# A change to a kernel

A Trainium2 kernel in Tile. Each change is traced through the code before it is run; then its result is given, and at the end why.

## The inputs

From the reference program:

~~~python
D_MODEL = 1024
BATCH = 1
SEQ = 1024
DEPTH = 1
PLE_DIM = 256
D_FF = 2816
EPS = 1e-6
GLA_HEADS = 4
GLA_DK = 128
GLA_DV = 256
GLA_LOWRANK = 16
GLA_TAU = 16.0
GLA_CHUNK = 64
DSA_HEADS = 8
DSA_LATENT = 128
IDX_HEADS = 8
IDX_DIM = 64
TOPK_MAX = 256
Q_BLOCK = 128
REL_BUCKETS = 32
REL_MAX_DIST = 128
IN_SIZES = (
    GLA_HEADS * GLA_DK,
    GLA_HEADS * GLA_DK,
    GLA_HEADS * GLA_DV,
    GLA_HEADS * GLA_DV,
    GLA_LOWRANK,
    DSA_HEADS * DSA_LATENT,
    DSA_LATENT,
    IDX_HEADS * IDX_DIM,
    IDX_DIM,
    IDX_HEADS,
    2 * D_MODEL,
)
D_IN = sum(IN_SIZES)
kernel_name = "gla_dsa_parallel_hybrid_macaron"
_drawn_inputs = setup_inputs
def setup_inputs(seed: int = 0) -> dict:
    key = jax.random.key(seed)
    ks = jax.random.split(key, 24)
    L, D, F = DEPTH, D_MODEL, D_FF
    def dense(k, shape, fan_in):
        return jax.random.normal(k, shape, jnp.float32) * (fan_in ** -0.5)
    def gain(k, shape):
        return 1.0 + 0.05 * jax.random.normal(k, shape, jnp.float32)
    return {
        "x": jax.random.normal(ks[0], (BATCH, SEQ, D), jnp.float32),
        "p": jax.random.normal(ks[1], (DEPTH, BATCH, SEQ, PLE_DIM), jnp.float32),
        "ffn1_norm": gain(ks[2], (L, D)),
        "ffn1_w_in": dense(ks[3], (L, D, 2 * F), D),
        "ffn1_w_out": dense(ks[4], (L, F, D), F),
        "mix_norm": gain(ks[5], (L, D)),
        "mix_w_in": dense(ks[6], (L, D, D_IN), D),
        "gla_alpha_w": dense(ks[7], (L, GLA_LOWRANK, GLA_HEADS * GLA_DK), GLA_LOWRANK),
        "gla_alpha_b": 0.1 * jax.random.normal(ks[8], (L, GLA_HEADS * GLA_DK), jnp.float32),
        "gla_out_norm": gain(ks[9], (L, GLA_HEADS * GLA_DV)),
        "gla_w_out": dense(ks[10], (L, GLA_HEADS * GLA_DV, D), GLA_HEADS * GLA_DV),
        "ckv_norm": gain(ks[11], (L, DSA_LATENT)),
        "dsa_w_out": dense(ks[12], (L, DSA_HEADS * DSA_LATENT, D), DSA_HEADS * DSA_LATENT),
        "rel_bias": 0.5 * jax.random.normal(ks[13], (REL_BUCKETS, DSA_HEADS), jnp.float32),
        "mix_w_out": dense(ks[14], (L, D, D), D),
        "ffn2_norm": gain(ks[15], (L, D)),
        "ffn2_w_in": dense(ks[16], (L, D, 2 * F), D),
        "ffn2_w_out": dense(ks[17], (L, F, D), F),
        "ple_norm": gain(ks[18], (L, D)),
        "ple_w_gate": dense(ks[19], (L, D, D), D),
        "ple_w_proj": dense(ks[20], (L, PLE_DIM, D), PLE_DIM),
        "final_norm": gain(ks[21], (D,)),
    }
def setup_inputs(seed=0):
    import zlib
    import numpy as np
    out = dict(_drawn_inputs(seed))
    spreads = {}
    factors = {'gla_alpha_b': 4.714,
     'gla_out_norm': 11.206,
     'ckv_norm': 8.0,
     'ffn2_norm': 3.299,
     'ple_norm': 55.328}
    for name, (base, spread) in spreads.items():
        noise = np.random.default_rng([zlib.crc32(name.encode()), seed]).standard_normal(out[name].shape)
        drawn = base * np.exp(spread * noise) if base else spread * noise
        out[name] = __import__('jax').numpy.asarray(drawn.astype(out[name].dtype))
    for name, factor in factors.items():
        out[name] = (out[name] * factor).astype(out[name].dtype)
    return out
~~~

## The kernel

This version passes the check below. Parts that the changes do not touch are left out, as marked.

~~~python
import collections
import math
from contextlib import ExitStack
import numpy as np
import concourse.bass as bass
import concourse.tile as tile
from concourse import mybir
F32 = mybir.dt.float32
FR = mybir.dt.float32r
U8 = mybir.dt.uint8
I32 = mybir.dt.int32
AF = mybir.ActivationFunctionType
ALU = mybir.AluOpType
AX = mybir.AxisListType
NOSYNC = mybir.DependencyInfo(mybir.DependencyClass.NoSync, mybir.DependencyReason.DATA)
PSUM = bass.MemoryType.PSUM
DRAM = bass.MemoryType.DRAM
P = 128
T = 1024
KD = 8
NF = 22
KP = KD // 2
FP = NF // 2
WINDOWS = ((0, 4), (4, 8), (8, 11))
ORDER = (0, 1, 2, 3, 4, 5, 6, 7)
AHEAD = 4
EPS = 1e-6
TOPK_PACE = 7.0
LAT_SHARE = 0.99
H = 4
LEVELS = (1, 2, 4, 8, 16, 32, 64)
AH = 8
SCALE = 128.0 ** -0.5
LOW31 = 2 ** 31 - 1
TINY = 2.0 ** -126
SIGNED = 6
TOPK_ROUND = 5.0
FUTURE = -2.0e38
NEG = -1.0e30
SEVEN = (1, 5, 6, 3, 7, 2, 4)
BLOCKS = ((1, 1), (1, 2), (2, 1), (2, 2))
BANK = {1: 0, 6: 0, 7: 0, 4: 0, 5: 1, 3: 1, 2: 2}
G1, GM, G2, GP, GF, GO = (8 * i for i in range(6))
GAB, GCK, NG = 48, 52, 53
MISC, IQ, DKV, GQ, GK, GV, DQ, GR, GT = 0, 1, 5, 6, 10, 14, 22, 30, 38
def F(ap):
    return ap.bitcast(F32)
class Layer:
    def __init__(self, tc, a):
        self.tc, self.nc, self.a = tc, tc.nc, a
        self.pe = None
        self.te, self.ve, self.ac, self.pl = (_InOrder(tc, getattr(tc.nc, e)) for e in ("tensor", "vector", "scalar", "gpsimd"))
    def pool(self, name, bufs=1, side=None, space=None):
        kw = {}
        if space is not None:
            kw["space"] = space
        if space is not DRAM:
            kw["reuse_waits"] = "tile"
        if side is not None:
            kw["side"] = side
        cm = self.tc.tile_pool(name=name, bufs=bufs, **kw)
        return cm
    def unit(self, pool, tag, name, dtype=F32, bufs=None, shape=(P, T)):
        kw = {} if bufs is None else {"bufs": bufs}
        return pool.tile(list(shape), dtype, tag=tag, name=name, **kw)
    def banks(self, **tags):
        if self.pe is not None:
            self.pe.close()
        self.pe = ExitStack()
        self.pp = self.pe.enter_context(self.pool("ps" + "".join(tags), space=PSUM))
        self.tags = tags
        self.turn = {"d": 0, "s": 0}
    def psum(self, shape, dtype, tag=None, name=None):
        if tag in self.tags:
            return self.pp.tile(shape, dtype, tag=tag, name=name, bufs=self.tags[tag])
        more = {"d": "e", "s": "t"}[tag]
        own = {"d": 2, "s": 1}[tag]
        n = own + self.tags.get(more, 0)
        i = self.turn[tag]
        self.turn[tag] = (i + 1) % n
        if i < own:
            return self.pg.tile(shape, dtype, tag=tag, name=name, bufs=own)
        return self.pp.tile(shape, dtype, tag=more, name=name, bufs=self.tags[more])
    def raw(self, src, kt, small=None):
        if small is not None:
            raw = small.tile([P, kt * P], F32, tag="m", name="wr")
        else:
            raw = self.wp.tile([P, kt * P], F32, tag="wr", name="wr", bufs=4)
        self.nc.sync.dma_start(raw, src)
        return raw
    def weight(self, src, kt, small=None, ac=None, eng=None, raw=None):
        nc = self.nc
        if raw is None:
            raw = self.raw(src, kt, small)
        if small is not None:
            wh, wl = (small.tile([P, kt * P], FR, tag="m", name=n) for n in ("wh", "wl"))
        else:
            wh, wl = (self.wp.tile([P, kt * P], FR, tag="w", name=n, bufs=5) for n in ("wh", "wl"))
        (ac or nc.scalar).activation(wh, raw, AF.Copy)
        (eng or self.weng).tensor_tensor(wl, raw, F(wh), op=ALU.subtract)
        return wh, wl
    def dense(self, src, kt, xs, w=None, halves=(0, 1), te=None, mid=None, order=None):
        te = te or self.nc.tensor
        wh, wl = w or self.weight(src, kt)
        ps = {h: self.psum([P, 512], F32, tag="d", name="pd") for h in halves}
        for i, k in enumerate(order or range(kt)):
            self.column(te, ps, (wh, wl), k, xs[k], i == 0, i == kt - 1)
            if mid is not None and i == kt - 3:
                next(mid, None)
        return [(slice(h * 512, h * 512 + 512), ps[h]) for h in halves]
    def column(self, te, ps, w, k, x, first, last):
        (wh, wl), (xh, xl) = w, x
        ks = slice(k * P, (k + 1) * P)
        for ww, moving in ((wh, (xh, xl)), (wl, (xh,))):
            for h in ps:
                for v in moving:
                    te.matmul(ps[h], ww[:, ks], v[:, h * 512:h * 512 + 512],
                              start=first and ww is wh and v is xh, stop=last and ww is wl)
    def split(self, src, pool, tag, gain=None, ac=None, eng=None):
        ac, eng = ac or self.nc.scalar, eng or self.nc.vector
        xh = pool.tile([P, T], FR, tag=tag, name="xh")
        xl = pool.tile([P, T], FR, tag=tag, name="xl")
        if gain is None:
            ac.activation(xh, src, AF.Copy)
            eng.tensor_tensor(xl, src, F(xh), op=ALU.subtract)
        else:
            g = self.gains[:, gain:gain + 1]
            ac.activation(xh, src, AF.Copy, scale=g)
            eng.scalar_tensor_tensor(xl, src, g, F(xh), op0=ALU.mult, op1=ALU.subtract)
        return xh, xl
    def rfactor(self, ss, n, out, direct=True, c0=0, c1=8):
        for _ in self.rsteps(ss, n, out, self.nc.tensor, direct, c0, c1):
            pass
    def rsteps(self, ss, n, out, te, direct=True, c0=0, c1=8):
        nc = self.nc
        nb = c1 - c0
        r = self.rp.tile([P, 8], F32, tag="r8", name="r8", bufs=2)[:, :nb]
# ... lines 138 to 155 left out
        rt = self.rp.tile([P, P], F32, tag="rt", name="rt", bufs=1)
        nc.vector.tensor_copy(rt[:nb, :], pt[:nb, :P])
        row = self.dr.tile([nb, P], F32, name="d_r")
        nc.sync.dma_start(row, rt[:nb, :])
        w = row[:, :]
        nc.sync.dma_start(out[:, c0 * P:c1 * P], bass.AP(w.tensor, w.offset, [[0, P], [1, nb * P]]))
    def products(self, a, w, plain):
        jobs = [_Job(a[w + "i"][f], KP, f < plain) for f in range(NF)]
        for wi, (k0, k1) in enumerate(WINDOWS):
            jobs += [_Job(a[f"{w}o{wi}"][n], k1 - k0) for n in range(KP)]
        return jobs
    def start(self, jobs):
        self.jobs = jobs
        self.loaded, self.ready, self.todo = 0, [], collections.defaultdict(list)
        self.next = (0, 0)
        self.load7()
    def load7(self):
        if self.loaded < len(self.jobs):
            j = self.jobs[self.loaded]
            self.loaded += 1
            for r, row in enumerate(((2, 1), (1, 1))):
                t = self.wp.tile([P, 1024], F32, tag="wr", name="wr", bufs=4)
                self.nc.sync.dma_start(t[:, :2 * j.n], j.src[r])
                for c in range(2):
                    j.blk[row[0], c + 1] = t[:, c * j.n:(c + 1) * j.n]
            j.w = {1: j.blk[1, 1], 2: j.blk[1, 2], 4: j.blk[2, 2], 7: j.blk[2, 1]}
    def sums7(self, job, step, eng=None):
        if job >= len(self.jobs):
            return
        j = self.jobs[job]
        p, x, y, op = (
            (5, (2, 1), (2, 2), ALU.add), (6, 5, (1, 1), ALU.subtract),
            (3, (1, 2), 6, ALU.subtract), (7, (1, 1), (2, 1), ALU.subtract))[step]
        x, y = (j.blk[v] if isinstance(v, tuple) else j.w[v] for v in (x, y))
        if p != 7:
            j.w[p] = self.wsp.tile([P, 512], F32, tag="ws", name="ws")[:, :j.n]
        (eng or self.pl).tensor_tensor(j.w[p], x, y, op=op)
    def headrest(self, src, n):
        w = self.wp.tile([P, 2, 512], FR, tag="w", name="w", bufs=5)
        self.ac.activation(w[:, 0, :n], src, AF.Copy)
        self.ve.tensor_tensor(w[:, 1, :n], src, F(w[:, 0, :n]), op=ALU.subtract)
        return w
    def split7(self):
        job, q = self.next
        if job < len(self.jobs):
            j = self.jobs[job]
            self.ready.append(self.headrest(j.blk[BLOCKS[q]] if j.plain else j.w[SEVEN[q]], j.n))
            self.next = (job, q + 1) if q < (3 if j.plain else 6) else (job + 1, 0)
    def seven(self, job):
        j, ps = self.jobs[job], {}
        for q, p in enumerate(SEVEN):
            at = BANK[p]
            new = at not in ps
            if new:
                ps[at] = self.psum([P, 512], F32, tag="d", name="pd")
            w = self.ready.pop(0)
            for i in range(j.n // P):
                x = j.ops[p][i]
                for ww, half in ((0, 0), (0, 1), (1, 0)):
                    self.te.matmul(ps[at], w[:, ww, i * P:(i + 1) * P], x[:, half * 512:half * 512 + 512],
                                   start=new and i == 0 and ww == 0 and half == 0,
                                   stop=(i + 1) * P == j.n and ww == 1, skip_group_check=True)
            j.done(p, ps[at])
            self.split7()
            if q < 4:
                self.sums7(job + 1, q, self.ve if job in self.crowded else None)
            if q == 3:
                self.load7()
            for f in self.todo.pop((job, q), []):
                f()
            yield q
    def later(self, job, q, f):
        self.todo[job + q // 7, q % 7].append(f)
    def head(self, src, pool, tag, gain=None):
        o = pool.tile([P, T], FR, tag=tag, name="xo")
        if gain is None:
            self.ac.activation(o[:, :512], src, AF.Copy)
        else:
            self.ac.activation(o[:, :512], src, AF.Copy, scale=gain)
        return o
    def rest(self, o, src, gain=None):
        if gain is None:
            self.ve.tensor_tensor(o[:, 512:], src, F(o[:, :512]), op=ALU.subtract)
        else:
            self.ve.scalar_tensor_tensor(o[:, 512:], src, gain, F(o[:, :512]), op0=ALU.mult, op1=ALU.subtract)
    def part(self, src, pool, tag):
        o = self.head(src, pool, tag)
        self.rest(o, src)
        return o
    def ffn(self, x, square, R, rs, gain2, d, keep, pool, hp, xa, follow, beside=None):
        nc = self.nc
        plain = sum(j.plain for j in self.jobs)
        lo, hi = slice(0, 512), slice(512, 1024)
        self.crowded = (NF - 1, NF)
        place = x.place
        def m(name="m"):
            return pool.tile([P, 512], F32, tag="m", name=name)
        if plain:
            for _ in range(4):
                self.split7()
            for j in range(KD):
                x.tile(j)
            for j in range(KD):
                square(j, x.hs[j])
            self.split7()
            self.split7()
            self.load7()
            x.sums(5)
# ... lines 264 to 268 left out
        H = [None] * KD
        hid, ts, sp = d["hid"], d["ts"], d["sp"]
        def source(p, j):
            t, h = {1: (hid[2 * j], lo), 2: (hid[2 * j + 1], lo), 3: (hid[2 * j + 1], hi), 5: (ts[2 * j], lo),
                    4: (ts[2 * j], hi), 6: (ts[2 * j + 1], lo), 7: (ts[2 * j + 1], hi)}[p]
            return t[:, h]
        def feed(wi):
# ... lines 276 to 278 left out
            def ask():
                while todo and len(asked) < 6:
                    p, i = todo.pop(0)
                    t = None
                    if wi or p not in (5, 6):
                        t = m("b")
                        nc.sync.dma_start(t, source(p, k0 + i))
                    asked.append((t, p, i))
            ask()
            yield 0
            for c in range(n):
                ask()
                t, p, i = asked.pop(0)
                if t is None:
                    pl, tag = place(p)
                    ops[wi][p][i] = o = pl.tile([P, T], FR, tag=tag, name="xo")
# ... lines 295 to 298 left out
        def bring(n):
            for j in (2 * n, 2 * n + 1):
                H[j] = hp.tile([P, T], F32, tag="h", name="hr")
                nc.sync.dma_start(H[j], (keep or self.a["xT"])[j])
        us = {}
        def sums(f):
            b1, b2 = us.pop(f - 1), us.pop(f)
            def apart(p, src):
                if f < 2 * WINDOWS[0][1]:
                    xh, xl = (pool.tile([P, 512], FR, tag="m", name="m") for _ in range(2))
                    self.ac.activation(xh, src, AF.Copy)
                    self.ve.tensor_tensor(xl, src, F(xh), op=ALU.subtract)
                    for h, t in ((lo, xh), (hi, xl)):
                        nc.sync.dma_start(sp[f - 1 + p - 5][:, h], F(t))
            ta, tb = (hp.tile([P, T], F32, tag="h", name="ts") for _ in range(2))
            self.later(f + 1, 2, lambda: (
                self.ve.tensor_tensor(ta[:, lo], b1[:, hi], b1[:, lo], op=ALU.subtract),
                self.pl.tensor_tensor(tb[:, hi], b2[:, hi], b1[:, hi], op=ALU.subtract)))
            self.later(f + 1, 4, lambda: self.ve.tensor_tensor(tb[:, lo], b2[:, hi], ta[:, lo], op=ALU.subtract))
            self.later(f + 1, 5, lambda: (
                self.pl.tensor_tensor(ta[:, hi], b2[:, lo], tb[:, lo], op=ALU.subtract),
                nc.sync.dma_start(ts[f - 1], ta), nc.sync.dma_start(ts[f], tb)))
            self.later(f + 1, 3, lambda: apart(5, ta[:, lo]))
            self.later(f + 1, 5, lambda: apart(6, tb[:, lo]))
        def hidden(f):
            g = pool.tile([P, T], F32, tag="t", name="g")
            u = us[f] = hp.tile([P, T], F32, tag="h", name="u")
            tt = self.ve.tensor_tensor
            def times_r(t, h):
                (self.ve if f in self.crowded else self.pl).tensor_tensor(t, t, R[:, h], op=ALU.mult)
            def final(A):
                self.ve.scalar_tensor_tensor(u[:, lo], A, 0.5, g[:, lo], op0=ALU.mult, op1=ALU.mult)
                nc.sync.dma_start(hid[f], u)
                if f % 2:
                    sums(f)
            def done(p, ps):
                if p in (1, 5, 6):
                    t, h = {1: (g, lo), 5: (u, hi), 6: (g, hi)}[p]
                    self.ac.activation(t[:, h], ps, AF.Copy)
                elif p == 7:
                    tt(u[:, hi], u[:, hi], ps, op=ALU.add)
                    self.ac.activation(g[:, hi], g[:, hi], AF.Silu)
                    times_r(g[:, hi], hi)
                elif p == 4:
                    self.ve.scalar_tensor_tensor(u[:, hi], u[:, hi], 0.5, g[:, hi], op0=ALU.mult, op1=ALU.mult)
                    self.ac.activation(g[:, lo], g[:, lo], AF.Silu)
                    times_r(g[:, lo], lo)
                    self.later(f + 1, 1, lambda: final(ps))
                else:
                    h = lo if p == 2 else hi
                    tt(g[:, h], g[:, h], ps, op=ALU.add)
                    tt(g[:, h], g[:, h], R[:, h], op=ALU.mult)
            return done
        def added(n, begin):
            def done(p, ps):
                i, h = {1: (0, lo), 5: (1, hi), 6: (0, hi), 3: (0, hi), 7: (1, hi), 2: (0, lo), 4: (1, lo)}[p]
                if begin and p == 1:
                    for x in (2 * n, 2 * n + 1):
                        H[x] = hp.tile([P, T], F32, tag="h", name="hr")
                t = H[2 * n + i][:, h]
                if begin and p in (1, 5, 6, 4):
                    self.ac.activation(t, ps, AF.Copy)
                else:
                    self.ve.tensor_tensor(t, t, ps, op=ALU.add)
            return done
        def late(x, h):
            t = m()
            nc.sync.dma_start(t, (keep or self.a["xT"])[x][:, h])
            self.later(NF + 2, 2 * x + (h is hi), lambda: self.ve.tensor_tensor(H[x][:, h], H[x][:, h], t, op=ALU.add))
        for f in range(plain, NF):
            self.jobs[f].ops = x.xs
        for wi in range(len(WINDOWS)):
            for n in range(KP):
                j = self.jobs[NF + wi * KP + n]
                j.ops, j.done = ops[wi], added(n, wi == 0 and n == 0)
        pps, ws = [], []
        def matmuls(f, kp, i, a, h, first, last):
            w, o, ps = ws[f][2 * a + i], x.alone[2 * kp + i, h], pps[f][a, h]
            ks = slice(kp * P, (kp + 1) * P)
            for ww, v in ((0, 0), (0, 512), (1, 0)):
                self.te.matmul(ps, w[:, ww, ks], o[:, v:v + 512], start=first and ww == 0 and v == 0,
                               stop=last and ww == 1)
        def evacuate(f):
            g = pool.tile([P, T], F32, tag="t", name="g")
            u = us[f] = (pool.tile([P, T], F32, tag="t", name="u") if f + 1 < plain else
                         hp.tile([P, T], F32, tag="h", name="u"))
            for a, t in enumerate((g, u)):
                for h in (lo, hi):
                    self.ve.tensor_tensor(t[:, h], pps[f][a, h.start], R[:, h], op=ALU.mult)
            self.ac.activation(g, g, AF.Silu)
            self.ve.scalar_tensor_tensor(u, u, 0.5, g, op0=ALU.mult, op1=ALU.mult)
            nc.sync.dma_start(hid[f], u)
            if f % 2:
                sums(f)
        if plain:
            pps.append({(a, h): self.psum([P, 512], F32, tag="d", name="pd") for a in range(2) for h in (0, 512)})
            ws.append([self.ready.pop(0) for _ in BLOCKS])
            for kp in range(KP):
                for a, i in ((a, i) for a in range(2) for i in range(2)) if kp == KP - 1 else \
                        ((a, i) for i in range(2) for a in range(2)):
                    for h in (0, 512):
                        matmuls(0, kp, i, a, h, kp == 0 and i == 0, kp == KP - 1 and i == 1)
            pps.append({})
            ws.append([self.ready.pop(0) for _ in BLOCKS])
            for a, h in ((0, 0), (0, 512), (1, 0), (1, 512)):
                if (a, h) == (1, 0):
                    next(rs, None)
                elif (a, h) == (0, 512):
                    next(rs)
                    x.sums(6)
                elif (a, h) == (1, 512):
                    evacuate(0)
                pps[1][a, h] = self.psum([P, 512], F32, tag="d", name="pd")
                for kp in range(KP):
                    for i in range(2):
                        matmuls(1, kp, i, a, h, kp == 0 and i == 0, kp == KP - 1 and i == 1)
            self.sums7(plain, 0, self.ve)
            self.split7()
            self.sums7(plain, 1, self.ve)
            self.sums7(plain, 2, self.ve)
            self.split7()
            self.split7()
            x.sums(7)
            self.sums7(plain, 3, self.ve)
            self.split7()
            self.later(plain, 1, lambda: evacuate(1))
        else:
            for q in (1, 2):
                self.later(plain, q, lambda: next(rs, None))
        self.later(plain, 0, lambda: x.sums(4))
        for q in (1, 2):
            self.later(plain, q, lambda q=q: x.rests(4, (2 * q - 2, 2 * q - 1)))
        feeds, made, turn = None, 0, 0
        follow, raws, xn = list(follow), [], None
        for job in range(plain, len(self.jobs)):
            if job < NF:
                self.jobs[job].done = hidden(job)
            out = job - NF
            last = job == len(self.jobs) - 1
            if out + 1 in (0, KP, 2 * KP):
                wi = (out + 1) // KP
                made, turn = 0, 0
                total, freed = 7 * (WINDOWS[wi][1] - WINDOWS[wi][0]), self.jobs[job].n // P
            if out == 2 * KP:
                square, Rn, rsn = self.squares(pool)
                xn = [None] * KD
            def take(*js):
                for j in js:
                    xn[j] = self.split(H[j], xa, "x", gain2 + j, self.ac, self.ve)
            for q in self.seven(job):
                if feeds is not None and out + 1 not in (-1, KP - 1, 2 * KP - 1):
                    turn += 1
                    while made < min(total, -(-total * turn // 13), freed * turn):
                        made = next(feeds)
                    if made == total:
                        feeds = None
                if out + 2 in (0, KP, 2 * KP) and q == 5:
                    feeds = feed((out + 2) // KP)
                    next(feeds)
                if 0 <= out < KP - 1 and q == 2:
                    bring(out + 1)
                if out == 1 and q in (3, 5):
                    for h in (lo, hi):
                        late(q // 4, h)
                if out > 2 * KP and q in (2, 4):
                    j = 2 * (out - 2 * KP - 1) + (q == 4)
                    square(j, H[j])
                    if j < 2:
                        take(j)
                if last:
                    if q < len(follow):
                        raws.append(self.raw(follow[q], KD))
# ... lines 471 to 478 left out
    def squares(self, tpool):
        ss = self.unit(self.rp, "ss", "ss", bufs=1)
        R = self.unit(self.rp, "R", "R", bufs=1)
        def square(j, h, tpool=tpool):
            if j == 0:
                self.ac.activation(ss, h, AF.Square)
            else:
                sq = self.unit(tpool, "t", "sq")
                self.ac.activation(sq, h, AF.Square)
                self.ve.tensor_tensor(ss, ss, sq, op=ALU.add)
        return square, R, self.rsteps(ss, T, R, self.te)
    def run(self):
# ... lines 491 to 498 left out
        for nm, n in (("h", 8), ("q", 4), ("k", 4), ("v", 8), ("sgr", 8), ("dq", 8), ("gate", 16),
                      ("og", 16), ("od", 16), ("hid", NF), ("h2", KD)):
            d[nm] = [dr.tile([P, T], F32, name=f"d_{nm}{i}") for i in range(n)]
        d["sp"] = [dr.tile([P, T], F32, name=f"d_sp{i}") for i in range(2 * KP)]
        d["ts"] = [dr.tile([P, T], F32, name=f"d_ts{i}") for i in range(NF)]
        d["dkv"] = dr.tile([P, T], F32, name="d_dkv")
        d["bias"] = dr.tile([P, AH, 256], F32, name="d_bias")
        d["rel"] = dr.tile([AH, 384], F32, name="d_rel")
# ... lines 507 to 510 left out
        xp = ex.enter_context(self.pool("x", bufs=16, side="right"))
        ef = ExitStack()
        hp = _Tagged(ef.enter_context(self.pool("h1")), {"h": 8})
        fp = self.wsp = _Tagged(ef.enter_context(self.pool("f1")), {"xb": 12, "t": 3, "m": 7, "ws": 3})
        self.gains = cp.tile([P, NG], F32, name="gains")
        nc.sync.dma_start(self.gains, a["gains"])
        self.first = []
# ... lines 518 to 524 left out
        self.ident = cp.tile([P, P], F32, name="ident")
        nc.sync.dma_start(self.ident, a["consts"][:, 0:128])
        self.ones = cp.tile([P, P], F32, name="ones")
        nc.vector.memset(self.ones, 1.0)
        self.mhalf = cp.tile([P, 16], F32, name="mhalf")
        nc.vector.memset(self.mhalf, -0.5)
        x = _Operands(self, hs, G1, True, lambda p: (xp, "x") if p < 5 else (fp, "xb"))
        hs, xs, R, rs = self.ffn(x, *self.squares(fp), GM, d, None, fp, hp, xp, (a["wm"][MISC], a["wm"][IQ]))
        for j in range(KD):
            nc.sync.dma_start(d["h"][j], hs[j])
# ... lines 535 to 539 left out
        mv = em.enter_context(self.pool("mv"))
        self.mixer_in(xs, (R, rs), d, mk, mv)
        self.banks(qk=3, pv=1, t=1)
        ea = ExitStack()
        at = ea.enter_context(self.pool("at"))
        gates = self.project([(GT + i, d["gate"][i], AF.Sigmoid) for i in range(16)], xs, R, mv)
        self.weave(self.latent(d, mk, at), gates, LAT_SHARE)
        ea.close()
# ... lines 548 to 552 left out
        ex = ExitStack()
        xp = ex.enter_context(self.pool("x2", bufs=16, side="right"))
        ey = ExitStack()
        yp = ey.enter_context(self.pool("y", bufs=16))
        hp = _Tagged(ey.enter_context(self.pool("h2")), {"h": 8})
        em = ExitStack()
        mg = _Tagged(em.enter_context(self.pool("mg")), {"t": 3})
        hs = [None] * KD
        fp = None
        x = _Operands(self, hs, G2, False, lambda p: (yp, "x") if p in (1, 2, 3, 5) else (fp, "xb"))
        square, R, rs = self.squares(mg)
        last = self.mixer_out(d, mg, xp, yp, hp, x, square)
        em.close()
        ex.close()
        ef = ExitStack()
        fp = self.wsp = _Tagged(ef.enter_context(self.pool("f2")), {"xb": 12, "t": 3, "m": 7, "ws": 3})
        self.start(self.products(a, "w2", 0))
        self.load7()
        self.sums7(0, 0, self.ve)
        self.split7()
        self.sums7(0, 1, self.ve)
        self.split7()
        x.sums(6, range(3))
        self.sums7(0, 2, self.ve)
        self.split7()
        x.sums(7, range(3))
        last()
        square(KD - 1, hs[KD - 1], fp)
        x.sums(6, (3,))
        x.tile(KD - 1)
        self.sums7(0, 3, self.ve)
        self.split7()
        x.sums(7, (3,))
        pxs = []
        def embedding():
            for j in range(2):
                pj = self.unit(fp, "t", "pj")
                nc.sync.dma_start(pj, a["pT"][j])
                pxs.append(self.split(pj, fp, "xb"))
        hs, xs, R, rs = self.ffn(x, square, R, rs, GP, d, d["h2"], fp, hp, yp, (a["wpg"][0], a["wpg"][1]), embedding)
        ss = self.unit(fp, "xb", "ss")
        Rf = self.unit(fp, "xb", "Rf")
        for half in range(2):
            cs = slice(half * 512, half * 512 + 512)
            def gate(n):
                return self.dense(a["wpg"][n], KD, xs, halves=(half,))[0][1]
            def proj(n, te=None):
                return self.dense(None, 2, pxs, w=self.weight(a["wpp"][n], 2, fp), halves=(half,), te=te)[0][1]
            done = []
            if half == 0:
                ws = [self.first.pop(0) for _ in range(2)]
                pgs = [{0: self.psum([P, 512], F32, tag="d", name="pd")} for _ in ws]
                for i, k in enumerate(ORDER[:6]):
                    self.column(self.te, pgs[0], ws[0], k, xs[k], i == 0, False)
                pps = [proj(0, self.te)]
                for i, k in enumerate(ORDER[:6]):
                    self.column(self.te, pgs[1], ws[1], k, xs[k], i == 0, False)
                pps.append(proj(1, self.te))
                for n in range(2):
                    for k in ORDER[6:]:
                        self.column(self.te, pgs[n], ws[n], k, xs[k], False, k == ORDER[-1])
                next(rs)
                pps.append(proj(2, self.te))
                pgs.append({0: self.dense(a["wpg"][2], KD, xs, halves=(0,), te=self.te, mid=rs)[0][1]})
                done = [(pp, pg[0]) for pp, pg in zip(pps, pgs)]
            for n in range(KD):
                pg, pp = done.pop(0)[::-1] if done else (gate(n), proj(n))
                t = self.unit(fp, "t", "t1")
                g, y = t[:, :512], t[:, 512:]
# ... lines 622 to 641 left out
        es.close()
    def weave(self, first, second, share):
        c1 = c2 = 0.0
        while True:
# ... lines 646 to 655 left out
        for _ in second:
            pass
    def mixer_in(self, xs, R, d, mk, mv):
        nc, a = self.nc, self.a
        wm = a["wm"]
        R, rs = R
        cm = mk.tile([P, P], F32, name="cm")
        nc.sync.dma_start(cm, a["consts"][:, 256:384])
        self.m1 = mk.tile([P, 256], F32, name="m1")
# ... lines 665 to 669 left out
        def proj(i, **kw):
            return self.dense(wm[i], KD, xs, **kw)
        first = [proj(MISC, te=self.te, w=self.first.pop(0), order=ORDER)]
        next(rs)
        first.append(proj(IQ, te=self.te, w=self.first.pop(0), mid=rs))
        self.weng = nc.vector
        self.misc = misc = mi.tile([P, T], F32, name="misc")
        for hs, pm in first[0]:
            nc.vector.tensor_tensor(misc[:, hs], pm, R[:, hs], op=ALU.mult)
        zero = mv.tile([P, T], F32, tag="ev", name="zero", bufs=2)
        nc.vector.memset(zero, 0.0)
        kst = mx.tile([P, T], FR, name="kst")
        kz0 = mx.tile([P, T], FR, name="kz0")
        kz1 = mx.tile([P, T], FR, name="kz1")
        klo = mx.tile([P, T], FR, tag="rl", name="klo", bufs=2)
# ... lines 685 to 692 left out
        iw = mx.tile([P, 8, 8], F32, name="iw")
        sc = [None, None] + [mk.tile([P, (b + 1) * P], F32, name=f"sc{b}") for b in range(2, 8)]
        self.sc = sc
        def index_query(n):
            q = mv.tile([P, T], F32, tag="ev", name="iq", bufs=2)
            for hs, pq in proj(IQ + n) if n else first[1]:
                nc.vector.tensor_tensor(q[:, hs], pq, R[:, hs], op=ALU.mult)
            qh = [mx.tile([P, T], FR, tag="qh", name="qh", bufs=4) for _ in range(2)]
            ql = mx.tile([P, T], FR, tag="ql", name="ql", bufs=2)
# ... lines 702 to 708 left out
        def index_score(n, qh, ql):
            for b in range(2, 8):
                nk = (b + 1) * P
                bs = slice(b * P, (b + 1) * P)
                for i in range(2):
# ... lines 714 to 722 left out
                    r = mx.tile([P, T], F32, tag="rl", name="relu", bufs=2)
# ... lines 724 to 741 left out
        dkv = mv.tile([P, T], F32, tag="ev", name="dkv", bufs=2)
# ... lines 743 to 757 left out
        for t, _ in enumerate(self.project(todo, xs, R, mv)):
# ... lines 759 to 766 left out
        for _ in rounds:
            pass
        eg.close()
    def topk(self, sc, cm, mv):
# ... lines 771 to 773 left out
        def small(name, dtype=F32):
            return mv.tile([P, 6], dtype, name=f"k_{name}")
# ... lines 776 to 778 left out
        junk = [mv.tile([P, T], U8, name=f"k_junk{i}") for i in range(2)]
# ... lines 780 to 786 left out
        ve = _InOrder(self.tc, nc.vector)
# ... lines 788 to 800 left out
        def update(bit, signed):
            c = slice(SIGNED - 2, 6) if signed else slice(0, SIGNED - 2)
            ve.tensor_tensor(t[:, c], s[:, c], thr[:, c], op=ALU.is_ge)
            ve.tensor_scalar(inc[:, c], t[:, c], -2.0 ** 31 if bit == 31 else 2.0 ** bit, None, op0=ALU.mult)
            ve.tensor_tensor(key[:, c], key[:, c], inc[:, c], op=ALU.bitwise_or)
            if bit == 31:
                ve.tensor_scalar(flip[:, c], key[:, c], 31, None, op0=ALU.arith_shift_right)
                ve.tensor_scalar(flip[:, c], flip[:, c], LOW31, None, op0=ALU.bitwise_xor)
                ve.tensor_scalar(flip[:, c], flip[:, c], LOW31 if signed else -2 ** 31, None,
                                 op0=ALU.bitwise_and if signed else ALU.bitwise_or)
# ... lines 811 to 846 left out
        for b in bl:
            n, c = (b + 1) * P, slice(b - 2, b - 1)
            le = junk[:, :n]
            eq, cum = (mv.tile([P, T], F32, tag="ev", name=nm, bufs=2)[:, :n] for nm in ("eq", "cum"))
# ... lines 851 to 858 left out
    def project(self, todo, xs, R, mv):
        nc = self.nc
        for w, dst, kind in todo:
            z = mv.tile([P, T], F32, tag="ev", name="z", bufs=2)
# ... lines 863 to 871 left out
    def gla(self, d, gp):
        nc, a = self.nc, self.a
        c8 = "p (c t) -> p c t"
        lm = gp.tile([P, len(LEVELS), 64], U8, name="lm")
        lf = gp.tile([P, len(LEVELS) * 64], F32, tag="A", name="lf", bufs=1)
        nc.sync.dma_start(lf, a["consts"][:, 1024:])
        nc.vector.tensor_copy(lm, lf.rearrange("p (l t) -> p l t", t=64))
        aw = gp.tile([P, H * P], F32, name="aw")
        nc.sync.dma_start(aw, a["alpha_w"])
        BUFS = {"e": 3, "X": 2, "o": 2}
        def u(tag, shape=(P, T), dtype=F32):
            return gp.tile(list(shape), dtype, tag=tag, name=f"g_{tag}", bufs=BUFS.get(tag, 1))
        def quarters(n=P):
            for g in range(2):
                yield slice(g * 4, g * 4 + 4), self.psum([P, 4, n], F32, tag="s", name="pq"), range(4 * g, 4 * g + 4)
        for h in range(H):
# ... lines 888 to 905 left out
            V = u("V", shape=(P, 8, 256))
# ... lines 907 to 914 left out
            A = u("A", shape=(P, 8, P))
# ... lines 916 to 921 left out
            for li, m in enumerate(LEVELS):
                nn = T // (2 * m)
                v3 = lambda t: t.rearrange("p (n j) -> p n j", j=2 * m)
                E, X = u("e"), u("X")
# ... lines 926 to 944 left out
            dec = gp.tile([P, 8], F32, tag="dec", name="dec", bufs=2)
# ... lines 946 to 960 left out
            S = u("S", shape=(P, 8, 256))
# ... lines 962 to 1005 left out
    def latent(self, d, mk, at):
        nc, a = self.nc, self.a
        BUFS = {"l": 5, "pt": 4, "q": 4, "ct": 2}
        def u(tag, shape=(P, T), dtype=F32):
            return at.tile(list(shape), dtype, tag=tag, name=f"a_{tag}", bufs=BUFS.get(tag, 1))
# ... lines 1011 to 1014 left out
        J = u("l")[:, :P]
# ... lines 1016 to 1021 left out
        X = u("pt", shape=(P, 4, 256))
# ... lines 1023 to 1042 left out
        ckh = at.tile([P, 8, P], FR, name="ckh")
        ckl = at.tile([P, 8, P], FR, name="ckl")
# ... lines 1045 to 1053 left out
        for pair in range(AH // 2):
            qs = []
            bias = at.tile([P, 2, 256], F32, tag="bias", name="bias", bufs=2)
# ... lines 1057 to 1061 left out
            for b in range(8):
# ... lines 1063 to 1066 left out
                for i in range(2):
# ... lines 1068 to 1077 left out
                    nm = at.tile([P, 256], F32, tag="nm", name="nm", bufs=4)
# ... lines 1079 to 1082 left out
                    st = at.tile([P, 6], F32, tag="st", name="st", bufs=4)
# ... lines 1084 to 1106 left out
                for s0 in range(0, b + 1, 4):
                    s1 = min(s0 + 4, b + 1)
                    ph = u("pt", shape=(P, 4, 256), dtype=FR)
                    pl = u("pt", shape=(P, 4, 256), dtype=FR)
                    for s in range(s0, s1, 2):
                        e = min(s + 2, s1) - s
# ... lines 1113 to 1116 left out
                        src = pt[:, :e].rearrange("p a b c -> p a (b c)")
                        xs = slice(s - s0, s - s0 + e)
                        nc.scalar.activation(ph[:, xs, :], src, AF.Copy)
                        nc.vector.tensor_tensor(pl[:, xs, :], src, F(ph[:, xs, :]), op=ALU.subtract)
                    for s in range(s0, s1):
                        x = s - s0
# ... lines 1123 to 1125 left out
                oh = at.tile([P, 256], FR, tag="oh", name="oh", bufs=2)
                ol = at.tile([P, 256], FR, tag="ol", name="ol", bufs=2)
# ... lines 1128 to 1134 left out
    def reload(self, src, pool):
        nc = self.nc
        xs = []
        for j in range(KD):
            xh = pool.tile([P, T], FR, tag="x", name="xh")
            xl = pool.tile([P, T], FR, tag="x", name="xl")
            nc.sync.dma_start(F(xh), src[2 * j])
            nc.sync.dma_start(F(xl), src[2 * j + 1])
            xs.append((xh, xl))
        return xs
    def mixer_out(self, d, mg, xp, yp, hp, x, square):
        nc, a = self.nc, self.a
        xs, ys, hs = [], [], x.hs
        ogs = self.reload(d["og"], xp)
        for n in range(KD):
            g = mg.tile([P, T], F32, tag="t", name="g")
            nc.sync.dma_start(g, d["gate"][n])
            y = hp.tile([P, T], F32, tag="h", name=f"y{n}")
            for h_, py in self.dense(a["wgo"][n], KD, ogs):
                nc.vector.tensor_tensor(y[:, h_], py, g[:, h_], op=ALU.mult)
            ys.append(y)
        ods = self.reload(d["od"], yp)
        for n in range(KD):
            g = mg.tile([P, T], F32, tag="t", name="g")
            nc.sync.dma_start(g, d["gate"][8 + n])
            y = ys[n]
            for h_, py in self.dense(a["wdo"][n], KD, ods):
                nc.vector.tensor_tensor(g[:, h_], py, g[:, h_], op=ALU.mult)
            nc.gpsimd.tensor_tensor(y, y, g, op=ALU.add)
            xs.append(self.split(y, xp, "x"))
        for n in range(KD):
            h = hs[n] = hp.tile([P, T], F32, tag="h", name=f"hm{n}")
            nc.sync.dma_start(h, d["h"][n])
            pss = self.dense(a["wmo"][n], KD, xs)
            def add(n=n, h=h, pss=pss):
                for h_, py in pss:
                    self.ve.tensor_tensor(h[:, h_], py, h[:, h_], op=ALU.add)
                nc.sync.dma_start(d["h2"][n], h)
            if n == KD - 1:
                return add
            add()
            square(n, h)
            x.tile(n)
            if n % 2 == 0:
                x.sums(5, (n // 2,))
                x.scaled((n // 2,))
class _InOrder:
    def __init__(self, tc, eng):
        self.tc, self.eng, self.last = tc, eng, None
    def __getattr__(self, name):
        def call(*args, **kw):
            ins = getattr(self.eng, name)(*args, **kw)
            if self.last is not None:
                self.tc.add_manual_dep(ins.ins, self.last, NOSYNC, reason="program order")
            self.last = ins.ins.name
            return ins
        return call
class _Job:
    def __init__(self, src, kps, plain=False):
        self.src, self.n, self.blk, self.plain = src, kps * P, {}, plain
class _Operands:
    def __init__(self, layer, hs, gain, plain, place):
        self.k, self.hs, self.plain, self.place = layer, hs, plain, place
        self.xs = {p: [None] * KP for p in SEVEN}
        self.alone, self.at = {}, {}
        self.gains = [layer.gains[:, gain + j:gain + j + 1] for j in range(KD)]
    def tile(self, j):
        lo, hi = slice(0, 512), slice(512, 1024)
        k, h, g = self.k, self.hs[j], self.gains[j]
        two = ([(1, lo)] + [(0, hi)] * self.plain) if j % 2 == 0 else [(3, hi), (2, lo)]
        os = [k.head(h[:, c], *self.place(p), g) for p, c in two]
        for (p, c), o in zip(two, os):
            k.rest(o, h[:, c], g)
            self.alone[j, c.start] = o
            if p:
                self.xs[p][j // 2] = o
    def scaled(self, kps=range(KP)):
        for c in (slice(0, 512), slice(512, 1024)):
            for kp in kps:
                t = self.hs[2 * kp][:, c]
                self.k.ac.activation(t, t, AF.Copy, scale=self.gains[2 * kp])
    def sums(self, p, kps=range(KP)):
        lo, hi = slice(0, 512), slice(512, 1024)
        for kp in kps:
            y1, y2 = self.hs[2 * kp], self.hs[2 * kp + 1]
            if p == 5:
                self.at[p, kp] = o = y1[:, lo]
                self.k.ve.tensor_tensor(o, y1[:, hi], o, op=ALU.subtract)
            else:
                self.at[p, kp] = o = {6: y1[:, lo], 7: y1[:, hi], 4: y2[:, lo]}[p]
                self.k.ve.scalar_tensor_tensor(o, y2[:, lo] if p == 4 else y2[:, hi], self.gains[2 * kp + 1],
                                               y1[:, hi] if p == 7 else y1[:, lo], op0=ALU.mult, op1=ALU.subtract)
        for kp in kps:
            self.xs[p][kp] = self.k.head(self.at[p, kp], *self.place(p), self.gains[2 * kp] if p == 5 else None)
        if p != 4:
            self.rests(p, kps)
    def rests(self, p, kps=range(KP)):
        for kp in kps:
            self.k.rest(self.xs[p][kp], self.at[p, kp], self.gains[2 * kp] if p == 5 else None)
class _Tagged:
    def __init__(self, pool, bufs):
        self.p, self.b = pool, bufs
    def tile(self, shape, dtype, tag=None, name=None, bufs=None):
        return self.p.tile(shape, dtype, tag=tag, name=name, bufs=bufs or self.b.get(tag, 1))
def _bucket(dist):
    d = np.maximum(dist, 0)
    ratio = np.maximum(d, 1).astype(np.float32) / np.float32(16)
    large = 16 + (np.log(ratio) / np.float32(math.log(8.0)) * np.float32(16)).astype(np.int32)
    return np.where(d < 16, d, np.minimum(large, 31))
def _consts():
# ... lines 1245 to 1251 left out
    for j in range(256):
        b = int(_bucket(np.array(255 - j)))
        c[b, 640 + j] += r
        c[31, 640 + j] -= r
    for l, m in enumerate(LEVELS):
        node, up = i // (2 * m), (i % (2 * m)) >= m
        c[:, 1024 + l * 64:1024 + (l + 1) * 64] = ((node[:, None] == node[None, :]) & (~up[:, None]))[:, up]
    return c
def _tiles(w, n):
    kt = w.shape[0] // P
    return np.ascontiguousarray(w.reshape(kt, P, n, P).transpose(2, 1, 0, 3).reshape(n, P, kt * P))
def _blocks(w, kp, n, pairs):
    w = w.reshape(kp, 2, P, 2, n, P) if pairs == "far" else w.reshape(kp, 2, P, n, 2, P).transpose(0, 1, 2, 4, 3, 5)
    w = w.transpose(4, 3, 2, 1, 0, 5)[:, ::-1]
    return np.ascontiguousarray(w).reshape(n, 2, P, 2 * kp * P)
def _cols(v):
    return v.reshape(-1, P).T
# ... lines 1269 to 1297 left out
def kernel(**inputs):
# ... lines 1299 to 1302 left out
    aps = {n: nc.dram_tensor(n, v.shape, mybir.dt.from_np(v.dtype), kind="ExternalInput").ap()
           for n, v in arrays.items()}
    aps["out"] = nc.dram_tensor("out", (KD, P, T), F32, kind="ExternalOutput").ap()
# ... lines 1306 to 1311 left out
~~~

## The check

Each version is built for the chip and then run in the instruction-level simulator with its race detector on. The run must end, and the outputs must be finite and agree with the reference within bounds. A version can fail by a data race, a semaphore race, a deadlock, NaN or inf, wrong values, a read of memory that it has not written, or a refusal by the build. The simulator fills memory that was never written with NaN and refuses most reads of bytes that still belong to an earlier tile. Tile gives a tile its slot at its first write; tiles of one tag take their slots in the order in which the code first writes them, while other ready work may be reordered; a deadlock over slots is found when the kernel is built.

## Change 1, to the kernel above

~~~diff
--- before.py
+++ after.py
@@ -217,9 +217,10 @@
                                    stop=(i + 1) * P == j.n and ww == 1, skip_group_check=True)
             j.done(p, ps[at])
             self.split7()
-            if q < 4:
-                self.sums7(job + 1, q, self.ve if job in self.crowded else None)
-            if q == 3:
+            step = q - 3 if job == 0 else q
+            if 0 <= step < 4:
+                self.sums7(job + 1, step, self.ve if job in self.crowded else None)
+            if step == 3:
                 self.load7()
             for f in self.todo.pop((job, q), []):
                 f()
@@ -348,7 +349,16 @@
                     h = lo if p == 2 else hi
                     tt(g[:, h], g[:, h], ps, op=ALU.add)
                     tt(g[:, h], g[:, h], R[:, h], op=ALU.mult)
-            return done
+            def first(p, ps):
+                if p == 3:
+                    held.append(ps)
+                    return
+                if p == 7:
+                    next(rs, None)
+                    done(3, held.pop())
+                done(p, ps)
+            held = []
+            return done if f or plain else first
         def added(n, begin):
             def done(p, ps):
                 i, h = {1: (0, lo), 5: (1, hi), 6: (0, hi), 3: (0, hi), 7: (1, hi), 2: (0, lo), 4: (1, lo)}[p]
@@ -422,12 +432,15 @@
             self.sums7(plain, 3, self.ve)
             self.split7()
             self.later(plain, 1, lambda: evacuate(1))
+            self.later(plain, 0, lambda: x.sums(4))
+            for q in (1, 2):
+                self.later(plain, q, lambda q=q: x.rests(4, (2 * q - 2, 2 * q - 1)))
         else:
-            for q in (1, 2):
-                self.later(plain, q, lambda: next(rs, None))
-        self.later(plain, 0, lambda: x.sums(4))
-        for q in (1, 2):
-            self.later(plain, q, lambda q=q: x.rests(4, (2 * q - 2, 2 * q - 1)))
+            end = KD - 1
+            self.later(0, 0, lambda: (x.tile(end, (0,)), x.bare(7, (KP - 1,))))
+            self.later(0, 1, lambda: (x.heads(7), x.rests(7), x.tile(end, (1,))))
+            self.later(0, 2, lambda: (next(rs), x.bare(4, (KP - 1,)), x.heads(4)))
+            self.later(0, 3, lambda: x.rests(4))
         feeds, made, turn = None, 0, 0
         follow, raws, xn = list(follow), [], None
         for job in range(plain, len(self.jobs)):
@@ -561,28 +574,25 @@
         fp = None
         x = _Operands(self, hs, G2, False, lambda p: (yp, "x") if p in (1, 2, 3, 5) else (fp, "xb"))
         square, R, rs = self.squares(mg)
-        last = self.mixer_out(d, mg, xp, yp, hp, x, square)
+        self.wsp = _Halves(mg)
+        def begin():
+            self.start(self.products(a, "w2", 0))
+            for i in (0, 1, 3, 2):
+                self.sums7(0, i, self.ve)
+        last = self.mixer_out(d, mg, xp, yp, hp, x, square, begin)
+        for _ in range(3):
+            self.split7()
         em.close()
         ex.close()
         ef = ExitStack()
         fp = self.wsp = _Tagged(ef.enter_context(self.pool("f2")), {"xb": 12, "t": 3, "m": 7, "ws": 3})
-        self.start(self.products(a, "w2", 0))
         self.load7()
-        self.sums7(0, 0, self.ve)
-        self.split7()
-        self.sums7(0, 1, self.ve)
-        self.split7()
-        x.sums(6, range(3))
-        self.sums7(0, 2, self.ve)
-        self.split7()
-        x.sums(7, range(3))
+        x.heads(6, range(KP - 1))
         last()
+        x.bare(6, (KP - 1,))
+        x.heads(6, (KP - 1,))
+        x.rests(6)
         square(KD - 1, hs[KD - 1], fp)
-        x.sums(6, (3,))
-        x.tile(KD - 1)
-        self.sums7(0, 3, self.ve)
-        self.split7()
-        x.sums(7, (3,))
         pxs = []
         def embedding():
             for j in range(2):
@@ -1142,7 +1152,7 @@
             nc.sync.dma_start(F(xl), src[2 * j + 1])
             xs.append((xh, xl))
         return xs
-    def mixer_out(self, d, mg, xp, yp, hp, x, square):
+    def mixer_out(self, d, mg, xp, yp, hp, x, square, begin):
         nc, a = self.nc, self.a
         xs, ys, hs = [], [], x.hs
         ogs = self.reload(d["og"], xp)
@@ -1162,10 +1172,16 @@
                 nc.vector.tensor_tensor(g[:, h_], py, g[:, h_], op=ALU.mult)
             nc.gpsimd.tensor_tensor(y, y, g, op=ALU.add)
             xs.append(self.split(y, xp, "x"))
+        w = None
         for n in range(KD):
+            if n == KD - 2:
+                begin()
             h = hs[n] = hp.tile([P, T], F32, tag="h", name=f"hm{n}")
             nc.sync.dma_start(h, d["h"][n])
-            pss = self.dense(a["wmo"][n], KD, xs)
+            pss = self.dense(a["wmo"][n], KD, xs, w=w)
+            if n == KD - 2:
+                w = self.weight(a["wmo"][n + 1], KD)
+                self.split7()
             def add(n=n, h=h, pss=pss):
                 for h_, py in pss:
                     self.ve.tensor_tensor(h[:, h_], py, h[:, h_], op=ALU.add)
@@ -1173,11 +1189,14 @@
             if n == KD - 1:
                 return add
             add()
+            x.tile(n)
             square(n, h)
-            x.tile(n)
             if n % 2 == 0:
                 x.sums(5, (n // 2,))
                 x.scaled((n // 2,))
+            else:
+                for p in (6, 7, 4):
+                    x.bare(p, (n // 2,))
 class _InOrder:
     def __init__(self, tc, eng):
         self.tc, self.eng, self.last = tc, eng, None
@@ -1192,16 +1211,27 @@
 class _Job:
     def __init__(self, src, kps, plain=False):
         self.src, self.n, self.blk, self.plain = src, kps * P, {}, plain
+class _Halves:
+    def __init__(self, pool):
+        self.pool, self.half = pool, None
+    def tile(self, shape, dtype, tag, name):
+        if self.half is None:
+            t = self.pool.tile([P, T], dtype, tag="t", name=name)
+            t, self.half = t[:, :512], t[:, 512:]
+        else:
+            t, self.half = self.half, None
+        return t
 class _Operands:
     def __init__(self, layer, hs, gain, plain, place):
         self.k, self.hs, self.plain, self.place = layer, hs, plain, place
         self.xs = {p: [None] * KP for p in SEVEN}
         self.alone, self.at = {}, {}
         self.gains = [layer.gains[:, gain + j:gain + j + 1] for j in range(KD)]
-    def tile(self, j):
+    def tile(self, j, which=(0, 1, 2)):
         lo, hi = slice(0, 512), slice(512, 1024)
         k, h, g = self.k, self.hs[j], self.gains[j]
         two = ([(1, lo)] + [(0, hi)] * self.plain) if j % 2 == 0 else [(3, hi), (2, lo)]
+        two = [t for i, t in enumerate(two) if i in which]
         os = [k.head(h[:, c], *self.place(p), g) for p, c in two]
         for (p, c), o in zip(two, os):
             k.rest(o, h[:, c], g)
@@ -1214,6 +1244,11 @@
                 t = self.hs[2 * kp][:, c]
                 self.k.ac.activation(t, t, AF.Copy, scale=self.gains[2 * kp])
     def sums(self, p, kps=range(KP)):
+        self.bare(p, kps)
+        self.heads(p, kps)
+        if p != 4:
+            self.rests(p, kps)
+    def bare(self, p, kps=range(KP)):
         lo, hi = slice(0, 512), slice(512, 1024)
         for kp in kps:
             y1, y2 = self.hs[2 * kp], self.hs[2 * kp + 1]
@@ -1224,10 +1259,9 @@
                 self.at[p, kp] = o = {6: y1[:, lo], 7: y1[:, hi], 4: y2[:, lo]}[p]
                 self.k.ve.scalar_tensor_tensor(o, y2[:, lo] if p == 4 else y2[:, hi], self.gains[2 * kp + 1],
                                                y1[:, hi] if p == 7 else y1[:, lo], op0=ALU.mult, op1=ALU.subtract)
+    def heads(self, p, kps=range(KP)):
         for kp in kps:
             self.xs[p][kp] = self.k.head(self.at[p, kp], *self.place(p), self.gains[2 * kp] if p == 5 else None)
-        if p != 4:
-            self.rests(p, kps)
     def rests(self, p, kps=range(KP)):
         for kp in kps:
             self.k.rest(self.xs[p][kp], self.at[p, kp], self.gains[2 * kp] if p == 5 else None)
~~~

### Trace

1. The diff, hunk by hunk.
- `seven`: for job 0, `step = q - 3`, so `sums7(1, ·)` moves to q = 3..6 and `load7` to q = 6.
- `hidden`: job 0 of a non-plain ffn uses `first`, which holds the product-3 bank and calls `next(rs, None)` at product 7.
- `ffn`: the non-plain branch spreads tile 7 and operands 7 and 4 over job 0, q = 0..3.
- `run`: `_Halves(mg)` serves as `wsp` for job 0, `begin` is passed to `mixer_out`, and the order before ffn changes.
- `mixer_out`: `begin()` at n = 6, weights of n = 7 made early, `split7`, `bare(6/7/4)` at odd n.
- `_Halves`, `tile(which)`, and `sums` cut into `bare`, `heads`, `rests`.

2. `seven`, job 0. Splits are four ahead: products 1, 5, 6, 3 are ready (one `split7` in `mixer_out`, three after it). At q = 0, 1, 2, `split7` makes products 7, 2, 4 of job 0. At q = 3 it makes product 1 of job 1 from `blk[1,1]`, loaded by the `load7` before ffn. Step 0 then writes `w[5]`, which the split at q = 4 reads; step 1 precedes the split at q = 5, and step 2 the split at q = 6. Step 3 writes `w[7]` in place at q = 6, before job 1's q = 0 split. Job 2 is loaded at job 0's q = 6, before `sums7(2, 0)` in job 1. The first ffn, if plain, starts at `range(plain, ...)`, so job 0 never reaches this code there. These steps are all written before being read.

3. `begin` uses order (0, 1, 3, 2). Step 0 reads `(2,1)` before step 3 overwrites it with `blk11 - blk21`. Step 2 needs `blk12` and `w[6]`, and step 1 has made the latter. The values agree with the old ones.

4. Do the "t" slots of `mg` suffice? `_Halves` gives `w[5]` and `w[6]` two halves of one [P, T] tile and `w[3]` half of a second. `square(6, h)` takes a third for `sq`. The pool has `{"t": 3}`, and all three sums are split before `em.close()`. Each slice is 512 wide and `j.n` is 512. This holds.

5. Tag "w", 5 slots: n = 5 takes 2, n = 6 takes 2, n = 7 takes 2, `split7` takes 1. The last two reuse those of n = 5, whose matmuls are already emitted and do not depend on `add(6)`. The next three splits take the slots of n = 6 and one of n = 7, whose matmuls come earlier too. Tag "wr", 4 slots: two for job 0, then raws 6 and 7, then job 1. Even if job 1 had to take job 0's slots, the last read of those is product 4's split at q = 2, and job 1 is first needed at q = 3. No cycle appears here.

6. Values of the operands. At odd n, `x.tile(n)` and `square(n, h)` read y2 before `bare(4)` rewrites `y2[:, lo]`. Bare 6 writes `y1[:, lo]`, bare 7 `y1[:, hi]`, bare 4 `y2[:, lo]` from the product-6 value, the same arithmetic as before. The three results lie in three different halves and stay intact until their heads. For pair 3: bare 6 comes after `last()`, bare 7 at q = 0, `tile(end, (1,))` reads `y2[:, lo]` at q = 1, and bare 4 comes at q = 2. Heads and rests of products 3, 7, 2, 4 are emitted before q = 3, 4, 5, 6. The numbers would be right.

7. The operands' lifetimes are now longer, so what does that hold? Which "h" slots are free when job 0 first writes `u`? The pool is `hp = _Tagged(..., {"h": 8})`, passed to ffn as `hp`. After `mixer_out`, hm0..hm7 occupy all eight slots; the y tiles had to give theirs up. In `hidden(0)`, `u = us[f] = hp.tile([P, T], F32, tag="h", name="u")` is a ninth tile of the tag. Its slot is claimed at first write.

8. When is that first write? `SEVEN = (1, 5, 6, 3, 7, 2, 4)`, so q = 0 is product 1, which writes `g[:, lo]`. At q = 1 product 5 reaches `first`, which passes it straight to `done`: `5: (u, hi)` and `self.ac.activation(t[:, h], ps, AF.Copy)`. So `u` needs a slot at q = 1. `j.done(p, ps[at])` precedes `split7` and precedes the popped `todo` callbacks of (0, 1).

9. Which hm tile has no later access? Facts from the callbacks:
- hs[0], hs[2], hs[4], hs[6]: `at[7, kp]` is `y1[:, hi]`, read by `x.heads(7), x.rests(7)` in the (0, 1) callback, after the `u` write.
- hs[1], hs[3], hs[5]: `at[4, kp]` is `y2[:, lo]`, read by `x.heads(4)` at (0, 2) and `x.rests(4)` at (0, 3).
- hs[7]: read by `tile(end, (1,))` at (0, 1) and written by `bare(4)` at (0, 2).
So none of the eight is released before the `u` write in program order.

10. Could the scheduler run the reads first? `heads(7)` is `self.k.ac.activation`, on the same `_InOrder` wrapper `self.ac` as the `u` copy. `add_manual_dep(ins.ins, self.last, NOSYNC, reason="program order")` chains each instruction to its predecessor, so `heads(7)` may not be scheduled until the `u` copy is. The `u` copy waits for a release of an hm tile. The even ones need `heads(7)` (behind it on `ac`), the odd ones need `heads(4)` (also behind it on `ac`), and hs[7] needs `tile(end, (1,))`, whose head is on `ac` too. This closes a cycle.

11. Did the base escape the same cycle? There `x.sums(7, ...)` finished before ffn, heads and rests included, and `later(plain, 0, lambda: x.sums(4))` made the last reads of the even tiles at q = 0. hs[0] was then free before `u` was written at q = 1. The count confirms that the slot came from those even tiles, and the moved `heads(7)` removes exactly that release. Left-out lines 264 to 268 are unchanged and cannot end a lifetime that later callbacks extend.

12. Remaining places. `first` holds product 3's bank (bank key 1, shared with 5) until product 7, which uses key 0. `next(rs)` at (0, 2) and `next(rs, None)` at product 7 precede `done(3)`, the first use of `R`. `rsteps` is partly left out, so its number of steps is not judged. The f2 pool overlays closed pools, with the new accesses emitted after the old reads.

13. Weighing: arithmetic, weight staging and the half tiles hold. The "h" tag needs nine live tiles in eight slots at job 0, q = 1, and the `ac` order chain forbids the only releases. This is independent of schedule and is met at build time, before any value exists. The forecast is a slot deadlock.

Verdict before the run: it deadlocks (chance of passing: 5 in 100).

### Result

The version deadlocked.

~~~text
DeadlockException: Deadlock detected!
Tile wr_15550 (needed by I-15551, InstDMACopy from kernel.py::178) is waiting for a slot of tag 'wr' (without tag= or offset=, a tile's tag is its name) of pool 'w1' (bufs=4); all of that tag's slots are held by wr_15188, wr_15190, wr_15346, wr_15348.
Tile u_15370 (needed by I-15405, InstActivation from kernel.py::1205) is waiting for a slot of tag 'h' of pool 'h2' (bufs=8); all of that tag's slots are held by hm0_14752, hm1_14823, hm2_14896, hm3_14969, hm4_15042, hm5_15115, hm6_15198, hm7_15280.
If the tiles on a line above must be live at the same time, raise bufs= for their tag or give some of them another tag.
  line 1340, in kernel: with tile.TileContext(nc, schedule_with_timeline_sim=True) as tc:
~~~

## Trying a fix

Steps 7 to 10 found it: `u_15370` waits in `h2` behind hm0 to hm7, whose releases follow its copy on `ac`. The `wr_15550` wait, job 2's load, is a consequence. Job 0's `u` needs another slot; tag "t" can hold it, as `evacuate` already does.

~~~diff
--- before.py
+++ after.py
@@ -324,5 +324,6 @@
         def hidden(f):
             g = pool.tile([P, T], F32, tag="t", name="g")
-            u = us[f] = hp.tile([P, T], F32, tag="h", name="u")
+            u = us[f] = (hp.tile([P, T], F32, tag="h", name="u") if f else
+                         pool.tile([P, T], F32, tag="t", name="u"))
             tt = self.ve.tensor_tensor
             def times_r(t, h):
~~~

Tag "t" has three slots: job 0's `g` and `u`, and job 1's `g` in the slot `sq` left. Job 2's `g` follows `final(0)` at (1, 1); job 3's follows the last read of this `u` at (2, 2). Job 1's `u` finds the hm tiles released after (0, 3). No pool grows. The remaining risk is a second fault in left-out lines, such as `rsteps` or its banks; a pass is likely. Chance of passing: 85 in 100.

The patched version passed the check.

The run confirms that a "t" slot for job 0's `u` breaks the wait and that no second fault shows in the check; it was not run on a chip. The patch cures the fault, adds no manual dependency and keeps the postponed heads. It gives up a spare "t" slot until job 2, q = 2. The forecast left `rsteps` and its banks open as left-out lines. Its count of tag "t" also leaves out the two `pj` tiles of `embedding`, since the call of `beside` is not among the printed lines. The pass covers both.

## Why change 1 failed

Tile gives a slot at the first write, and `_InOrder` keeps the instructions issued through one wrapper in code order through `add_manual_dep`. A first write therefore cannot wait for a release that needs a later instruction of the same chain. Both rules come from the stated check and the code. The kernel before the change was protected because all of `sums(7)` ran before `ffn` and `sums(4)` ran at q = 0.

On a chip. The build stops while the instructions are being ordered, so no program exists and nothing reaches a chip.

The trace in hindsight. The forecast was right, by the real cause. Step 10 decided it, and steps 7 to 9 supplied the count. Step 9 leaves out that `bare(4)` also reads hs[6] at (0, 2), and that `heads(4)` and `rests(4)` read hs[7] at (0, 2) and (0, 3); this only lengthens the lives of those tiles. Step 5 did not foresee the reported "wr" wait, but its slot sequence matches the four holders, two tiles of job 0 and two of job 1. Step 11 set aside lines 264 to 268, which are left out; the holders in the message agree that they free no hm tile before `u`'s write. Step 12 left `rsteps` open; the build stop did not settle it, but the patched version keeps that callback order and passes.

To carry over. When a change postpones the last uses of tiles that fill a tag, find the next first write to that tag and check that at least one release does not depend on that write, whether through the same `_InOrder` chain or through any other dependences.
